# A change to a kernel

A Trainium2 kernel in raw Bass. Each change is traced through the code before it is run; then its result is given, and at the end why.

## The inputs

From the reference program:

~~~python
D_MODEL = 1024
BATCH = 1
SEQ = 256
DEPTH = 2
N_MEM = 256
N_MIXERS = 2
D_MIX = D_MODEL
XA_HEADS = 4
XA_HEAD_DIM = D_MODEL // 16
D_XA = XA_HEADS * XA_HEAD_DIM
D_TOK = D_MIX - D_XA
CONV_WIDTH = 3
ML_HEADS = 4
ML_HEAD_DIM = D_TOK // ML_HEADS
ML_CHUNK = 64
QK_CONV_WIDTH = 4
D_FF = 256 * int(math.ceil(8 * D_MODEL / 3 / 256))
LN_EPS = 1e-5
DEEPNORM_ALPHA = (2.0 * DEPTH) ** 0.25
DEEPNORM_BETA = (8.0 * DEPTH) ** -0.25
N_CONV_LAYERS = (DEPTH + 1) // 2
N_MLSTM_LAYERS = DEPTH // 2
D_IN_CONV = 3 * D_TOK + D_XA
D_IN_MLSTM = 4 * D_TOK + 2 * ML_HEADS + D_XA
DEPTH_2 = 1
CHUNK = 64
MAX_STREAM_CHUNKS = 64
POOL_WINDOWS = (2, 4, 8, 16)
POOL_GROUPS = len(POOL_WINDOWS)
D_POOL = D_MODEL // 2
POOL_GW = D_POOL // POOL_GROUPS
D_CONV = D_MODEL // 2
CONV_WIDTH_2 = 31
N_HEADS = 8
QK_NOPE = 64
QK_ROPE = 32
V_HEAD = 64
Q_LORA = 384
KV_LORA = 256
ROPE_THETA = 10000.0
Q_BLOCK = 128
N_BRANCH = 3
OFF_CONV = D_POOL
OFF_Q = OFF_CONV + 2 * D_CONV
N_EXPERTS = 16
def setup_inputs(seed=0):
    out = dict(first_inputs(seed))
    for name, value in second_inputs(seed + 1).items():
        if name != "x":
            out[name + "_2"] = value
    return out
def setup_inputs(seed=0):
    import zlib
    import numpy as np
    out = dict(_drawn_inputs(seed))
    spreads = {}
    factors = {'head_norm_g': 4.162,
     'b_gate_2': 2.727,
     'conv_b_2': 3.393,
     'conv_ln_g_2': 3.398,
     'conv_ln_b_2': 8.0,
     'q_norm_g_2': 8.0,
     'kv_norm_g_2': 4.369,
     'ln2_b_2': 2.796,
     'pool_scale_2': 5.841}
    for name, (base, spread) in spreads.items():
        noise = np.random.default_rng([zlib.crc32(name.encode()), seed]).standard_normal(out[name].shape)
        drawn = base * np.exp(spread * noise) if base else spread * noise
        out[name] = jnp.asarray(drawn.astype(out[name].dtype))
    for name, factor in factors.items():
        out[name] = (out[name] * factor).astype(out[name].dtype)
    return out
~~~

## The kernel

This version passes the check below. Parts that the changes do not touch are left out, as marked.

~~~python
import collections
import math
from contextlib import ExitStack
import numpy as np
import concourse.bass as bass
from concourse import mybir
from concourse.alu_op_type import AluOpType as ALU
D = 1024
T = 256
FF = 2816
NEXP = 16
NG = 4
# ... lines 13 to 17 left out
TILE = 2048
# ... lines 19 to 22 left out
    def ffn(gate, up, down, gi, ui, di, chunks, up0, late=None):
# ... lines 24 to 33 left out
    def rows(name, idx, blocks, n0, n1, step=2):
# ... lines 35 to 88 left out
    return tiles
def tile_width(t):
# ... lines 91 to 97 stand in the diff
    POFF[_n] = (_o, _o + _w)
    _o += _w
# ... lines 100 to 104 left out
FIXED = 4
RANKED = NEXP - FIXED
# ... lines 107 to 111 left out
KIND = (2, 0, 0, 0, 1, 2)
ROOM = 4 * [32] + [96] + 6 * [64] + 5 * [32]
# ... lines 114 to 120 stand in the diff
    return (v, n, j) == (0, JOBS - 1, 5)
def job_columns(n):
    return sorted({q for _, _, q in PIECES[n]})
# ... lines 124 to 137 left out
def expert_tiles(gated):
    order = []
# ... lines 140 to 156 left out
        self.sem, self.step, self.value, self.after, self.dry = sem, step, 0, {}, True
    def up(self, *events):
        self.value += self.step
        for event in events:
            self.after[event] = self.value
        return self.sem, self.step
    def at(self, *event):
        return self.sem, self.after.get(event, self.step) if self.dry else self.after[event]
# ... lines 165 to 167 left out
        self.after[event] = self.value
# ... lines 169 to 174 left out
    def wait_ge(self, sem, value):
        if self.met.get(id(sem), 0) < value:
            self.e.wait_ge(sem, value)
            self.met[id(sem)] = value
# ... lines 179 to 192 left out
    def tile(self, look=LOOK):
        self.upto(self.taken + look)
        self.taken += 1
# ... lines 196 to 212 left out
def blocks(ap, n):
    return ap.rearrange("p (b n) -> p b n", n=n)
# ... lines 215 to 217 left out
def part_cuts(t):
    kb = t[3] - t[2]
# ... lines 220 to 223 left out
    def __init__(self, ar, at=0):
        self.ar, self.at = ar, at
    def take(self, n):
        self.at += n
        assert self.at <= AR, self.at
        return self.ar[:, self.at - n:self.at]
def program(nc, A, out):
    f32, f32r, i32 = mybir.dt.float32, mybir.dt.float32r, mybir.dt.int32
    ACT = mybir.ActivationFunctionType
    X = mybir.AxisListType.X
    ctx = ExitStack()
    with ctx:
# ... lines 236 to 248 left out
        xe = nc.alloc_sbuf_tensor_at("xe", [128, 2, 8, T], f32, offset=xs_at)
# ... lines 250 to 252 left out
        hf = sb("hf", [128, 2, 2, T])
        hs_at = -(-nc.sbuf_base // 32) * 32
        hhi = sb("hhi", [128, 2, 2, T], f32r)
        hlo = sb("hlo", [128, 2, 2, T], f32r)
        hs = nc.alloc_sbuf_tensor_at("hs", [128, TILE], f32, offset=hs_at)
# ... lines 258 to 265 stand in the diff
        ve = sb("ve", [128, 2])
        rstd = sb("rstd", [128, 2])
# ... lines 268 to 275 left out
        def P(name, a=0, b=None):
            lo, hi = POFF[name]
            return par[:, lo + a:(hi if b is None else lo + b)]
        ident = P("ident")
        gbv = gb[:, :, :].rearrange("p a d -> p (a d)")
# ... lines 281 to 287 left out
        slot_in = [Signal(sem(f"s_slot{i}"), 16) for i in range(WSLOTS + len(ONCE))]
        late_in = [[Signal(sem(f"s_late{k}{i}"), 16) for i in range(4)] for k in range(2)]
        par_in, brow_in, pos_in, x_in, mem_in, p_in, gb_in, gbin_in, hn_in, out_in = [
# ... lines 291 to 294 left out
        router_in = Signal(sem("s_router"), 16)
# ... lines 296 to 305 left out
        etiles = [expert_tiles(v == 0) for v in range(PASSES)]
# ... lines 307 to 314 left out
        place = {}
# ... lines 316 to 334 left out
        arena = Arena(ar)
# ... lines 336 to 341 left out
        arena = Arena(ar)
# ... lines 343 to 364 left out
        arena = Arena(ar)
# ... lines 366 to 393 left out
        S = [up_wsum[:, 0:384], up_wsum[:, 384:768], tmp.rearrange("p s n -> p (s n)")[:, 0:384]]
# ... lines 395 to 398 left out
        sq = zc[:, :, 0:256]
        pTr = kT[:, 0, :, :]
        def held(i):
            return [hold[h * NS + i % NS][:, :] for h in range(2)]
# ... lines 403 to 408 stand in the diff
        wslots += [held(out2_0 + 2)[1], *held(out2_0 + 3), raw[slot[out2_0 + 1]][:, :], *held(m_ple)]
# ... lines 410 to 416 stand in the diff
        earlier = arena.take(128)
        allone = arena.take(128)
# ... lines 419 to 421 left out
        wr = blocks(arena.take(128), NEXP)
        rv = arena.take(32 * 6).rearrange("p (s t n) -> p s t n", s=6, t=2)
        aff, sel_r, s3, s4, oh2, desc = [rv[:, i, :, :] for i in range(6)]
        oh1 = arena.take(32).rearrange("p (t n) -> p t n", t=2)
        gk = arena.take(8).rearrange("p (t g) -> p t g", t=2)
        by_expert = arena.take(6 * 16).rearrange("p (s n) -> p s n", n=16)
        by_column = arena.take(6 * 16).rearrange("p (s n) -> p s n", n=16)
# ... lines 429 to 440 stand in the diff
        flag = arena.take(4)
# ... lines 442 to 446 left out
        xes = [xe[:, 0, :, :], blocks(r[:, :, :].rearrange("p t d -> p (t d)"), T)]
        pg = blocks(P("pool_w"), T)
        y_hi, y_lo = [z[:, :, :, :].rearrange("p s b n -> p (s b n)") for z in (hhi, hlo)]
        tok_hi, tok_lo = [z[:, :, :].rearrange("p b n -> p (b n)").rearrange("p (t d) -> p t d", t=2) for z in (mhi, mlo)]
# ... lines 451 to 465 left out
        def tensor(e):
# ... lines 467 to 469 left out
            def mm(o, l, rr, start, stop):
                return e.matmul(o, l, rr, start=start, stop=stop)
            def tr(o, i, n):
                return e.transpose(o, i, ident[0:n, 0:n])
            class Tile:
# ... lines 475 to 483 left out
                def used(self):
                    return ("tile", self.i)
            def claim(b, *key):
                if b in holder:
                    need.wait_ge(*emptied(holder[b]))
                holder[b] = key
                place[key] = bank_t[b]
                return bank_t[b]
            def bank(*key):
                st["bank"] += 1
                return claim((st["bank"] - 1) % 4, *key)
# ... lines 495 to 511 left out
            def pair(key, w, hi, lo, wait, m=128):
# ... lines 513 to 515 left out
                ins.then_inc(*pe.up(("bank", key), w.used()))
            def parted(key, w, wait):
                for j in range(2):
# ... lines 519 to 528 left out
                    ins.then_inc(*pe.up(("bank", (*key, j)), *([w.used()] if j else [])))
            def parted_early(key, w, wait):
# ... lines 531 to 542 left out
                for j in range(2):
                    ins[j].then_inc(*pe.up(("bank", (*key, j)), *([w.used()] if j else [])))
# ... lines 545 to 629 left out
            def turn_x(n, t, q):
                b = bank("turn", n, t, q)
                need.wait_ge(*dve.at("x", n, t, q))
                for k in range(4):
                    kb = 4 * q + k
                    ins = tr(b[:, 128 * k:128 * k + 128], x[:, t, 128 * kb:128 * kb + 128], 128)
                ins.then_inc(*pe.up(("bank", ("turn", n, t, q)), ("turned", n, t)))
            def turned(n, t):
                for q in range(2):
                    turn_x(n, t, q)
# ... lines 640 to 819 left out
            for i, wdt in ((0, 512), (1, 256)):
                w = Tile("w_uq_2", 512 * i)
                for t in range(2):
                    rows_of(w, t, mhi[:, 4:7, :], mlo[:, 4:7, :], 0, [(y[2 * t + i][:, 0:wdt], 0, wdt)], True, True,
                            lambda k: need.wait_ge(*dve.at("latT", 1, 1)), [[("uq", i), w.used()]] if t else ())
# ... lines 825 to 828 left out
            for t in range(2):
                rows_of(w, t, hhi[:, 0, :, :], hlo[:, 0, :, :], 0, [(y[2 * t + i][:, :], 512 * i, 512 * i + 512) for i in range(2)], True, True,
                        lambda k: need.wait_ge(*dve.at("latT", 1, 1)), [[("y", "ukv", t, 0)], [("y", "ukv", t, 1)] + ([w.used()] if t else [])])
            gate = {"n": 0}
            def gate_half():
# ... lines 834 to 839 left out
                ins.then_inc(*pe.up(("bank", ("gate", n, j, f)), *([w.used()] if f else [])))
            def project(name, hi, lo, wait, banks):
                for j in range(2):
# ... lines 843 to 846 left out
                    ins.then_inc(*pe.up(("projected", name, j), w.used()))
# ... lines 848 to 868 left out
            def turn_p(h):
# ... lines 870 to 873 left out
                ins.then_inc(*pe.up(("bank", ("pT", h))))
            def values(h):
# ... lines 876 to 881 left out
                need.wait_ge(*act.at("pT", h))
# ... lines 883 to 897 left out
            ins.then_inc(*pe.up(("bank", ("mean",))))
# ... lines 899 to 901 left out
            need.wait_ge(*act.at("sq"))
# ... lines 903 to 907 left out
            b = bank("rstd")
            need.wait_ge(*dve.at("dg"))
            mm(b[:, 0:256], ones, dg, True, True).then_inc(*pe.up(("bank", ("rstd",))))
            assert gate["n"] == 24
            project("mla_proj_2", mhi[:, 0:4, :], mlo[:, 0:4, :], lambda k: need.wait_ge(*dve.at("headsT", 1)),
                    [claim(4 + j, "y", "mla", j) for j in range(4)])
            project("conv_proj_2", mhi[:, 4:8, :], mlo[:, 4:8, :], lambda k: need.wait_ge(*dve.at("convT")),
                    [bank("convp", j) for j in range(4)])
            big_rows("out2", "w_out_2", 4, mhi, mlo, lambda j, k: need.wait_ge(*dve.at("merged", j)), tail=True)
            def affinities(t):
                if t == 0:
                    claim(4, "router")
# ... lines 920 to 929 stand in the diff
                b = place["pleg", c]
                i = enumber[0]["gate", 0, c]
                need.wait_ge(*slot_in[i_slot(0, i)].at("we", 0, i))
                w = blocks(wslots[i_slot(0, i)], T)
                for k in range(8):
                    if k == at:
                        step()
# ... lines 937 to 955 stand in the diff
                need.wait_ge(*pool.at("earlier"))
                mm(b[:, 0:16], earlier, oh1[:, 0, :], True, True)
                mm(b[:, 16:32], earlier, oh1[:, 1, :], True, False)
                mm(b[:, 16:32], allone, oh1[:, 0, :], False, True)
                mm(b[:, 32:48], allone, oh1[:, 0, :], True, False)
                mm(b[:, 32:48], allone, oh1[:, 1, :], False, True).then_inc(*pe.up(("bank", ("places",))))
            def spread():
                b = bank("placesT")
                need.wait_ge(*dve.at("columns"))
# ... lines 965 to 972 stand in the diff
                def weights_in(n, q, j, width=D):
                    i = enumber[v][n, q, j]
                    need.wait_ge(*slot_in[i_slot(v, i)].at("we", v, i))
# ... lines 976 to 985 stand in the diff
                            for z, src in enumerate((tok_hi, tok_lo)):
# ... lines 987 to 999 left out
                def up(n, j):
                    if j == 0:
                        claim(4 + 2 * (n % 2), "egate", v, n)
                        claim(5 + 2 * (n % 2), "eup", v, n)
                    out = [place["egate", v, n], place["eup", v, n]]
                    c0 = group_at(n)
                    ws = [(p0, p1, weights_in(n, q, j)) for p0, p1, q in PIECES[n]]
                    need.wait_ge(*s.act.at("gx", v, group_of(n), j))
                    for k in (2 * j, 2 * j + 1):
                        for z in range(2):
                            for p0, p1, w in ws:
                                ins = mm(out[z][p0:p1, :], xes[group_of(n) % 2][:, k, c0 + p0:c0 + p1], w[:, k % 2, 512 * z:512 * z + 512], k == 0, k == 7)
                    ins.then_inc(*s.pe.up(("used", v, n, j), *([("up", v, n)] if j == 3 else [])))
# ... lines 1013 to 1025 left out
                def down(n, i):
# ... lines 1027 to 1035 left out
                    ins.then_inc(*s.pe.up(("bank", ("ey", v, n, i)), ("used", v, n, j)))
# ... lines 1037 to 1115 left out
        def scalar(e):
            need = Need(e)
            def took(key):
                return ("empty", key)
# ... lines 1120 to 1134 left out
            def from_bank(key, o, i, *events, **k):
                need.wait_ge(*pe.at("bank", key))
                copy(o, i(place[key]), **k).then_inc(*act.up(took(key), *events))
# ... lines 1138 to 1182 left out
            def turned(n, t, qs=(0, 1)):
                for q in qs:
                    need.wait_ge(*pe.at("bank", ("turn", n, t, q)))
                    if n == 7:
                        need.wait_ge(*wlo_made.at(out2_0 + 2, len(part_cuts(tiles[out2_0 + 2])) - 2))
                        copy(xT7[:, 4 * q:4 * q + 4, 128 * t:128 * t + 128],
                             blocks(place["turn", n, t, q][:, :], 128)).then_inc(*act.up(took(("turn", n, t, q)), ("xT7", t, q)))
                        continue
                    copy(xhi[:, 4 * q:4 * q + 4, 128 * t:128 * t + 128],
                         blocks(place["turn", n, t, q][:, :], 128)).then_inc(*act.up(("xhi", n, q, t)))
# ... lines 1193 to 1420 left out
            for t in range(2):
# ... lines 1422 to 1427 left out
                copy(kf[:, t, :, 64:96], kr[:, t, :].unsqueeze(1).to_broadcast([128, 8, 32])).then_inc(*act.up(("kf", t)))
            gate = {"n": 0}
            def gate_half():
# ... lines 1431 to 1436 left out
                e.activation(gate_t[n][j][:, 256 * f:256 * f + 256], place["gate", n, j, f][:, 0:256], ACT.Identity if n else ACT.Sigmoid,
                             bias=P("b_gate", blk, blk + 1)).then_inc(*act.up(("gate", n, j), took(("gate", n, j, f))))
            def gate_sigmoid(n, j):
                o = gate_t[n][j]
                need.wait_ge(*act.at("gate", n, j))
                e.activation(o, o, ACT.Sigmoid).then_inc(*act.up(("gates", n, j)))
            for n in range(8):
                gate_half()
                if n == 1:
                    for i in range(2):
                        need.wait_ge(*pe.at("bank", ("poolw", i)))
                        for g in (2 * i, 2 * i + 1):
                            copy(mhi[:, g, :], place["poolw", i][:, 256 * (g % 2):256 * (g % 2) + 256],
                                 scale=P("pool_scale", g, g + 1)).then_inc(*act.up(("poolhi", i)))
# ... lines 1451 to 1478 left out
            need.wait_ge(*dve.at("centred"))
            e.activation(sq, ca, ACT.Square).then_inc(*act.up(("sq",)))
# ... lines 1481 to 1487 left out
            for k in range(4):
                e.activation(ca[:, k, :], ca[:, k, :], ACT.Silu, bias=P("conv_lb", k, k + 1),
                             scale=P("conv_g", k, k + 1)).then_inc(*act.up(("ca", k)))
# ... lines 1491 to 1500 left out
            e.dma_start(pTr, blocks(A["pT"][:, :], T)).then_inc(*p_in.up(("pT",)))
# ... lines 1502 to 1508 left out
            need.wait_ge(*p_in.at("pT"))
# ... lines 1510 to 1515 stand in the diff
            def embedded(t, n):
                from_bank(("ple", t, n), pp[:, t, 512 * n:512 * n + 512], flat, ("pp", t, n))
            def tokens(t):
                need.wait_ge(*dve.at("x", 7, t, 1))
                copy(tok_hi[:, t, :], x[:, t, :]).then_inc(*act.up(("tokhi", t)))
            def gate_part(c):
                need.wait_ge(*pe.at("bank", ("pleg", c)))
# ... lines 1523 to 1537 stand in the diff
                def gather(G):
                    w_ = 128 * len(group_jobs(G))
# ... lines 1540 to 1555 left out
                def take(n, i):
                    need.wait_ge(*s.pe.at("bank", ("ey", v, n, i)))
                    if n:
                        need.wait_ge(*s.pe.at("back", v, n - 1, i, 1))
                    copy(y_hi[:, 512 * i:512 * i + 512], place["ey", v, n, i][:, :]).then_inc(*s.act.up(("yhi", v, n, i)))
# ... lines 1561 to 1604 left out
        def vector(e):
            need = Need(e)
            def took(key):
                return ("empty", key)
# ... lines 1609 to 1621 left out
            def rest(lo, src, hi, event, scale=None):
                need.wait_ge(*act.at(*event))
                if scale is None:
                    return e.tensor_tensor(lo, src, hi.bitcast(f32), ALU.subtract)
                return e.scalar_tensor_tensor(out=lo, in0=src, scalar=scale, in1=hi.bitcast(f32), op0=ALU.mult, op1=ALU.subtract)
            def then(ins, *events):
                ins.then_inc(*dve.up(*events))
                need.wait_ge(*dve.now())
# ... lines 1630 to 1660 left out
                        then(e.tensor_tensor(corr[j], corr[j], place["up", f, c, j][:, 0:256], ALU.add), took(("up", f, c, j)))
# ... lines 1662 to 1673 left out
            def add(n, t, h, tag, half):
                y = place["y", tag, 2 * t + h]
                need.wait_ge(*pe.at("y", tag, t, h))
                alpha = ALPHA1 if n < 6 else ALPHA2
                e.scalar_tensor_tensor(out=half_of(r7 if n == 7 else r, t, h), in0=half_of(x, t, h), scalar=2 * alpha if half else alpha, in1=y[:, :],
                                       op0=ALU.mult, op1=ALU.add,
                                       accum_out=rsum[:, t, h:h + 1]).then_inc(*dve.up(("r", n, t, h), took(("y", tag, 2 * t + h))))
            def mean(n, t):
                need.wait_ge(*dve.at("r", n, t, 1))
                e.tensor_scalar(nmu[:, t:t + 1], rsum[:, t, 0:1], rsum[:, t, 1:2], -1.0 / D, ALU.add,
                                ALU.mult).then_inc(*dve.up(("nmu", n, t)))
            def sums(n, t, tag, half):
                add(n, t, 0, tag, half)
                add(n, t, 1, tag, half)
                mean(n, t)
            def centre(n, t, gbt, loaded):
                need.wait_ge(*loaded)
                need.wait_ge(*dve.at("nmu", n, t))
                e.scalar_tensor_tensor(out=x[:, t, :], in0=(r7 if n == 7 else r)[:, t, :], scalar=nmu[:, t:t + 1], in1=gbt[:, 0:D], op0=ALU.add,
                                       op1=ALU.mult).then_inc(*dve.up(("centred", n, t)))
            def variance(n, t):
                eps = 4 * LN_EPS if n in TWICE else LN_EPS
                need.wait_ge(*act.at("sq", n, t))
                e.tensor_scalar(ve[:, t:t + 1], dev[:, t:t + 1], 1.0 / D, eps, ALU.mult, ALU.add).then_inc(*dve.up(("ve", n, t)))
            def scaled(n, t, gbt, dst=x):
                need.wait_ge(*dve.at("centred", n, t))
                need.wait_ge(*pool.at("rstd", n, t))
                for h in range(2):
                    sums_too = {} if dst is x else {"accum_out": rsum[:, t, h:h + 1]}
                    e.scalar_tensor_tensor(out=half_of(dst, t, h), in0=half_of(x, t, h), scalar=rstd[:, t:t + 1],
                                           in1=gbt[:, D + 512 * h:D + 512 * h + 512], op0=ALU.mult, op1=ALU.add,
                                           **sums_too).then_inc(*dve.up(("x", n, t, h), ("r", n + 0.5, t, h)))
            def turned(n, t, qs=(0, 1)):
                for q in qs if n != 7 else ():
                    rest(xlo[:, 4 * q:4 * q + 4, 128 * t:128 * t + 128], blocks(place["turn", n, t, q][:, :], 128),
                         xhi[:, 4 * q:4 * q + 4, 128 * t:128 * t + 128],
                         ("xhi", n, q, t)).then_inc(*dve.up(("xT", n, q, t), took(("turn", n, t, q))))
            def layer_norm(n, tag, half, loaded, fill=(), opening=False):
# ... lines 1712 to 1750 left out
                    ins = e.tensor_scalar(ang[:, t, :], P("invf"), posf[:, t:t + 1], None, ALU.mult)
# ... lines 1752 to 1822 left out
                        ins = e.tensor_scalar(gs[:, i, :], b[32 * i:32 * i + 4, 0:256], P("b_gates", 0, 1)[32 * i:32 * i + 4], None,
                                              ALU.add)
# ... lines 1825 to 1893 left out
            layer_norm(1, ("ffn", 0), True, gb_in.at("gb", 0), [lambda: w.tile(1), lambda: w.tile(1)])
# ... lines 1895 to 1898 left out
            layer_norm(3, ("ffn", 1), True, gb_in.at("gb", 2), [lambda: w.tile(1)], opening=True)
            ffn(2, True)
            layer_norm(4, ("ffn", 2), True, gb_in.at("gb", 3), [lambda: w.tile(1)])
# ... lines 1902 to 2012 left out
            for n in range(8):
                gate_half()
                if n == 1:
                    for g in range(4):
                        rest(mlo[:, g, :], place["poolw", g // 2][:, 256 * (g % 2):256 * (g % 2) + 256], mhi[:, g, :], ("poolhi", g // 2),
                             P("pool_scale", g, g + 1)).then_inc(*dve.up(("poolT", g), *([took(("poolw", g // 2))] if g % 2 else [])))
# ... lines 2019 to 2026 left out
            def scores(h):
                i = h % 3
                need.wait_ge(*pe.at("bank", ("scores", h)))
                need.wait_ge(*pe.at("bank", ("pT", h - 3) if h > 2 else ("poolw", 1)))
# ... lines 2031 to 2047 left out
            need.wait_ge(*pe.at("bank", ("mean",)))
            e.tensor_tensor(ca, ca, place["mean",][:, 0:256].unsqueeze(1).to_broadcast([128, 4, 256]),
                            ALU.subtract).then_inc(*dve.up(("centred",), took(("mean",))))
# ... lines 2051 to 2062 left out
            need.wait_ge(*pe.at("bank", ("rstd",)))
            need.wait_ge(*dve.at("centred"))
            e.tensor_tensor(ca, ca, place["rstd",][:, 0:256].unsqueeze(1).to_broadcast([128, 4, 256]),
                            ALU.mult).then_inc(*dve.up(("normed",), took(("rstd",))))
            rest(mlo[:, 4:8, :], ca, mhi[:, 4:8, :], ("convhi",)).then_inc(*dve.up(("convT",)))
# ... lines 2068 to 2073 left out
            for i in range(2):
# ... lines 2075 to 2081 left out
                for j in (2 * i, 2 * i + 1):
                    rest(mlo[:, 2 * j:2 * j + 2, :], mgb[:, 2 * j:2 * j + 2, :], mhi[:, 2 * j:2 * j + 2, :],
# ... lines 2084 to 2093 stand in the diff
                then(e.tensor_reduce(m_, src, X, ALU.max))
                then(e.tensor_tensor(oh, src, m_.unsqueeze(2).to_broadcast([128, 2, n]), ALU.is_equal))
                need.wait_ge(*pool.at("desc"))
                then(e.tensor_tensor(oh, oh, dd, ALU.mult))
# ... lines 2098 to 2104 stand in the diff
                e.tensor_tensor(pr[:, :, 0:3], sg4[:, :, 0:3], sg4[:, :, 1:4], ALU.add)
                e.tensor_tensor(pr[:, :, 3:5], sg4[:, :, 0:2], sg4[:, :, 2:4], ALU.add)
                then(e.tensor_tensor(pr[:, :, 5:6], sg4[:, :, 0:1], sg4[:, :, 3:4], ALU.add))
                then(e.tensor_reduce(gsc.rearrange("p t g -> p (t g)"), pr, X, ALU.max))
# ... lines 2109 to 2126 left out
            def placing(first_jobs):
                b = place["places",]
                need.wait_ge(*pe.at("bank", ("places",)))
                posm = by_expert[:, 0:2, :]
                then(e.scalar_tensor_tensor(out=posm, in0=blocks(b[:, 0:32], 16), scalar=1e4, in1=oh1, op0=ALU.add, op1=ALU.mult))
                e.tensor_copy(by_expert[:, 4, :], b[:, 32:48])
                then(e.tensor_scalar(posm, posm, 1e4, None, ALU.subtract))
                need.wait_ge(*pool.at("desc"))
# ... lines 2135 to 2140 stand in the diff
                     took(("places",)))
                square = [128, RANKED, RANKED]
                then(e.tensor_tensor(order, key.unsqueeze(1).to_broadcast(square), key.unsqueeze(2).to_broadcast(square), ALU.is_gt))
                then(e.tensor_reduce(rank, order, X, ALU.add))
                then(e.tensor_tensor(order, rank.unsqueeze(1).to_broadcast(square), slot_row[:, 0:RANKED].unsqueeze(2).to_broadcast(square),
                                     ALU.is_equal))
                for s0, s1, event in ((4, 6, "counted"), (0, 4, "columns")):
# ... lines 2148 to 2153 left out
                    if event == "counted":
# ... lines 2155 to 2158 left out
                        e.tensor_scalar(flag[:, 1:2].bitcast(i32), flag[:, 0:1], 0.5, None, ALU.is_gt).then_inc(*dve.up(("flag",)))
# ... lines 2160 to 2162 left out
            def experts(v, s, part=range(JOBS + 1), amid=None):
# ... lines 2164 to 2197 left out
                def take(n, i):
                    need.wait_ge(*s.act.at("yhi", v, n, i))
                    c0, c1 = 512 * i, 512 * i + 512
                    e.tensor_tensor(y_lo[:, c0:c1], place["ey", v, n, i][:, :], y_hi[:, c0:c1].bitcast(f32),
                                    ALU.subtract).then_inc(*s.dve.up(("ysplit", v, n, i), took(("ey", v, n, i))))
                def add(n, i):
                    if n == JOBS - 1 and v in (0, PASSES - 1):
                        return
                    for t in range(2):
                        need.wait_ge(*s.pe.at("back", v, n, i, t))
                        xa = half_of(x, t, i)
                        if n or v > 1:
                            need.wait_ge(*s.dve.at("added", t, *((v, n - 1) if n else (v - 1, JOBS - 1)), i))
                        elif v:
                            need.wait_ge(*s.dve.at("added", t))
                        else:
                            need.wait_ge(*dve.at("token", t))
                            need.wait_ge(*pe.at("turned", 7, t))
                        if v == 0 and n == max(GATE_AT):
                            need.wait_ge(*dve.at("enriched", t))
                        if n or v:
                            ins = e.tensor_tensor(xa, xa, place["back", v, n, i, t][:, :], ALU.add)
                        else:
                            ins = e.scalar_tensor_tensor(out=xa, in0=xa, scalar=ALPHA2, in1=place["back", v, n, i, t][:, :], op0=ALU.mult, op1=ALU.add)
                        ins.then_inc(*s.dve.up(("added", t), ("added", t, v, n, i), took(("back", v, n, i, t))))
# ... lines 2223 to 2266 left out
                for n in part:
# ... lines 2268 to 2284 left out
                    if n < JOBS:
                        gated(n)
# ... lines 2287 to 2295 stand in the diff
                need.wait_ge(*dve.at("flag"))
                e.reg_load(reg, flag[0:1, 1:2].bitcast(i32))
# ... lines 2298 to 2339 left out
        def gpsimd(e):
            need = Need(e)
            def then(ins, *events):
                ins.then_inc(*pool.up(*events))
                need.wait_ge(*pool.now())
            def rstd_of(n, t):
                need.wait_ge(*dve.at("ve", n, t))
                e.tensor_tensor(rstd[:, t:t + 1], ve[:, t:t + 1], mhalf[:, 0:1], ALU.pow).then_inc(*pool.up(("rstd", n, t)))
# ... lines 2348 to 2364 left out
            e.affine_select(out=sel, in_=sel, compare_op=ALU.not_equal, fill=1.0, base=0, pattern=[[-1, 4], [0, 128]],
                            channel_multiplier=1).then_inc(*pool.up(("sel",)))
# ... lines 2367 to 2370 left out
            def weights(h):
                need.wait_ge(*act.at("decay", h))
                for c in (0, 256):
                    ins = e.affine_select(out=wt[:, h, c:c + 128], in_=wt[:, h, c:c + 128], compare_op=ALU.is_ge, fill=0.0, base=0,
                                          pattern=[[1, 128]], channel_multiplier=-1)
# ... lines 2376 to 2401 left out
            for n in range(16):
# ... lines 2403 to 2414 stand in the diff
            for i, step in enumerate((64, 96, 32)):
# ... lines 2416 to 2425 left out
            then(e.affine_select(out=roomT, in_=roomT, compare_op=ALU.not_equal, fill=96.0, base=-4, pattern=[[0, 1]],
                                 channel_multiplier=1))
            then(e.affine_select(out=roomT, in_=roomT, compare_op=ALU.is_ge, fill=32.0, base=10, pattern=[[0, 1]],
                                 channel_multiplier=-1))
# ... lines 2430 to 2435 stand in the diff
            pool.mark("end")
# ... lines 2437 to 2444 left out
        def sync(e):
# ... lines 2446 to 2454 left out
            def load_expert(v, i, late=None):
                n, q, j = etiles[v][i]
                at, g = i_slot(v, i), eplace[v, i]
                if late is not None:
                    c0, c1 = LATE[late:late + 2]
                    e.dma_start(wslots[at][:, c0:c1], A["we"][bass.ds(rows_of[q] + 128 * j, 128), c0:c1] if q in rows_of else
                                A["we"][0:128, c0:c1]).then_inc(*late_in[late][job_columns(n).index(q)].up(("late", late, q)))
                    return
# ... lines 2463 to 2471 stand in the diff
                    need.wait_ge(*(over if v_ else main).pe.at("used", v_, *[etiles[v_][i_][m] for m in (0, 2)]))
                elif wslot_after[turn_of[g]] is None:
                    need.wait_ge(*pe.at("bank", ("rstd",)))
                elif wslot_after[turn_of[g]][0] == "norm":
                    need.wait_ge(*dve.at("centred", 7, 1))
                    need.wait_ge(*act.at("sq", 7, 1))
                elif wslot_after[turn_of[g]][0] == "raw":
# ... lines 2479 to 2494 left out
                if halved(v, n, j):
                    e.dma_start(wslots[at][:, 0:LATE[0]], src[:, 0:LATE[0]]).then_inc(*slot_in[at].up(("we", v, i)))
                else:
                    e.dma_start(wslots[at], src).then_inc(*slot_in[at].up(("we", v, i)))
# ... lines 2499 to 2524 left out
            for i in range(4, len(etiles[0])):
                if i == EARLY_SLOTS:
                    need.wait_ge(*dve.at("merged", 3))
                    e.dma_start(wr, blocks(A["wr"][:, :], NEXP)).then_inc(*router_in.up(("router",)))
                load_expert(0, i)
# ... lines 2530 to 2536 stand in the diff
                s.mark("end")
# ... lines 2538 to 2556 left out
        for engine in (tensor, scalar, vector, gpsimd, sync):
# ... lines 2558 to 2560 left out
        with nc.Block() as block:
            @block.sync
            def _(e):
                sync(e)
            @block.scalar
            def _(e):
                scalar(e)
            @block.vector
            def _(e):
                vector(e)
            @block.gpsimd
            def _(e):
                gpsimd(e)
            @block.tensor
            def _(e):
                tensor(e)
def feature_major(a):
    a = np.asarray(a)
    n = a.shape[-1] // 128
    a = a.reshape(-1, n, 128).transpose(2, 1, 0)
    return a.reshape(128, -1)
# ... lines 2582 to 2584 left out
def lay_out(inputs):
# ... lines 2586 to 2597 left out
    up = a["exp_w_up_2"][0].reshape(NEXP, 4, 2, 128, D).transpose(0, 1, 3, 2, 4).reshape(NEXP, 4, 128, 2 * D)
# ... lines 2599 to 2601 left out
    def put(name, v):
        lo, hi = POFF[name]
        par[:v.shape[0], lo:hi] = v.reshape(v.shape[0], -1)
# ... lines 2605 to 2611 left out
    put("pool_scale", feature_major(a["pool_scale_2"][0]))
    put("q_g", feature_major(a["q_norm_g_2"][0]))
    put("kv_g", feature_major(a["kv_norm_g_2"][0]))
    put("pool_w", np.ascontiguousarray(a["pool_w_2"][0].transpose(1, 0, 2)))
    put("ident", np.eye(128, dtype=np.float32))
    mask = np.zeros((128, 384), np.float32)
# ... lines 2618 to 2623 stand in the diff
    g = [a["ln_g"][l, j] for l in range(2) for j in range(3)] + [a["ln_in_g_2"], a["ln1_g_2"][0], a["ln2_g_2"][0]]
    b = [a["ln_b"][l, j] for l in range(2) for j in range(3)] + [a["ln_in_b_2"], a["ln1_b_2"][0], a["ln2_b_2"][0]]
    ln = np.stack([np.concatenate([p, q]) for p, q in zip(g, b)])
    rows = np.concatenate([a["b_gates"][0], a["router_bias_2"], a["head_norm_g"][0].reshape(-1)])[None, :]
# ... lines 2628 to 2634 left out
    wr = a["w_router_2"].reshape(8, 128, NEXP).transpose(1, 0, 2).reshape(128, -1)
# ... lines 2636 to 2650 left out
~~~

## The check

Each version is built for the chip and then run in the instruction-level simulator with its race detector on. The run must end, and the outputs must be finite and agree with the reference within bounds. A version can fail by a data race, a semaphore race, a deadlock, NaN or inf, wrong values, a read of memory that it has not written, or a refusal by the build. The simulator fills memory that was never written with NaN and refuses most reads of bytes that still belong to an earlier tile.

## Change 1, to the kernel above

~~~diff
--- before.py
+++ after.py
@@ -91,7 +91,7 @@
     return (t[3] - t[2]) * (t[5] - t[4])
 PARAMS = [("conv_w", 18), ("qkconv", 48), ("conv_dw", 124), ("conv_b", 4), ("conv_g", 4), ("conv_lb", 4),
           ("b_gate", 24), ("pool_scale", 4), ("q_g", 3), ("kv_g", 2), ("pool_w", 512),
-          ("ident", 128), ("mask", 384), ("invf", 16), ("b_gates", 1)]
+          ("ident", 128), ("mask", 384), ("invf", 16), ("b_gates", 1), ("ln1_b", 8)]
 POFF = {}
 _o = 0
 for _n, _w in PARAMS:
@@ -114,7 +114,7 @@
 JOBS, PASSES = len(PIECES), 8
 WSLOTS = 15
 LATE = (2 * 512, 3 * 512, 4 * 512)
-ONCE = (0, 1, 15, 16)
+ONCE = (0, 1, 7, 16, 17)
 EARLY_SLOTS = 7
 EROWS = 768
 def halved(v, n, j):
@@ -258,8 +258,10 @@
         gb = sb("gb", [128, 2, D])
         par = sb("par", [128, NPAR])
         brow = sb("brow", [128, 24])
+        kv_at = -(-nc.sbuf_base // 32) * 32
         kT = sb("kT", [128, 2, 2, T])
         vm = sb("vm", [128, 2, 2, T])
+        kv = nc.alloc_sbuf_tensor_at("kv", [128, TILE], f32, offset=kv_at)
         rsum = sb("rsum", [128, 2, 2])
         nmu = sb("nmu", [128, 2])
         dev = sb("dev", [128, 2])
@@ -403,6 +405,7 @@
         m_ple = out2_0 + 4
         pp = blocks(held(out2_0 + 2)[0], D)
         r7 = blocks(raw[slot[out2_0 + 1]][:, :], D)
+        xTc = hf[:, :, :, :].rearrange("p a b n -> p (a b n)").rearrange("p (k n) -> p k n", n=128)
         xT7 = blocks(raw[slot[out2_0 + 2]][:, :], T)
         wslots = [xe[:, 1, :, :].rearrange("p b n -> p (b n)")] + [ar[:, TILE * i:TILE * (i + 1)] for i in range(4)]
         wslots += held(out2_0 + 1) + [raw[slot[i]][:, :] for i in (out2_0 + 3, m_ple)]
@@ -410,7 +413,7 @@
         wslot_after = [None] * 5 + [("tile", out2_0 + 1)] * 2 + [("raw", out2_0 + 3), ("raw", m_ple)]
         wslot_after += [("tile", out2_0 + 2), ("tile", out2_0 + 3), ("tile", out2_0 + 3), ("norm", 7), ("tile", m_ple), ("tile", m_ple)]
         assert len(wslots) == len(wslot_after) == WSLOTS
-        wslots += [xe[:, 0, :, :].rearrange("p b n -> p (b n)"), r[:, :, :].rearrange("p t d -> p (t d)"), gbv, hs[:, :]]
+        wslots += [xe[:, 0, :, :].rearrange("p b n -> p (b n)"), r[:, :, :].rearrange("p t d -> p (t d)"), kv[:, :], gbv, hs[:, :]]
         arena = Arena(ar, 4 * TILE)
         sel16 = vm[:, :, :, :].rearrange("p a b n -> p (a b n)")[0:16].rearrange("p (q n) -> p q n", n=64)
         hTb = kT[:, :, :, :].rearrange("p a b n -> p a (b n)").rearrange("p a (k n) -> p a k n", n=128)
@@ -429,12 +432,16 @@
         wgt = by_expert[:, 2:4, :]
         posq, wgtq = by_column[:, 0:2, :], by_column[:, 2:4, :]
         key, rank = arena.take(RANKED), arena.take(RANKED)
-        order = arena.take(RANKED * RANKED).rearrange("p (r e) -> p r e", e=RANKED)
+        order_ = arena.take(RANKED * RANKED)
+        order = order_.rearrange("p (r e) -> p r e", e=RANKED)
+        wrb = order_[:, 0:128].rearrange("p (k n) -> p k n", n=NEXP)
+        cbw = by_expert[:, 4, :]
         picked_ = hf[:, :, :, :].rearrange("p a b n -> p (a b n)")
         first_row = arena.take(16).bitcast(i32)
         room = arena.take(16)
         roomT = arena.take(1)[0:16]
         excess = arena.take(16)
+        cbias = excess
         posT = arena.take(T)[0:16]
         posvT = arena.take(T)[0:16]
         posv = arena.take(32).rearrange("p (t n) -> p t n", t=2)
@@ -920,10 +927,23 @@
                 b = place["router",]
                 need.wait_ge(*router_in.at("router"))
                 for k in range(8):
-                    need.wait_ge(*act.at("xT7", t, k // 4))
-                    ins = mm(b[:, 16 * t:16 * t + 16], xT7[:, k, 128 * t:128 * t + 128], wr[:, k, :], k == 0, k == 7)
-                if t:
-                    ins.then_inc(*pe.up(("bank", ("router",))))
+                    need.wait_ge(*act.at("xTc" if t else "xT7", t, k // 4))
+                    rows_t = xTc[:, k, :] if t else xT7[:, k, 0:128]
+                    ins = mm(b[:, 16 * t:16 * t + 16], rows_t, wr[:, k, :], k == 0, k == 7)
+                ins.then_inc(*pe.up(("affine", t), *([("bank", ("router",))] if t else [])))
+            def shift():
+                b = bank("cbias")
+                need.wait_ge(*pool.at("allone"))
+                need.wait_ge(*dve.at("cbw"))
+                mm(b[:, 0:16], allone, cbw, True, True).then_inc(*pe.up(("bank", ("cbias",))))
+            def turn_centred():
+                for q in range(2):
+                    b = bank("turnc", q)
+                    need.wait_ge(*dve.at("centred", 7, 1))
+                    for k in range(4):
+                        kb = 4 * q + k
+                        ins = tr(b[:, 128 * k:128 * k + 128], x[:, 1, 128 * kb:128 * kb + 128], 128)
+                    ins.then_inc(*pe.up(("bank", ("turnc", q))))
             def gate_part(c, t, at=None, step=None):
                 if t == 0:
                     claim((7, 4, 6, 4)[c], "pleg", c)
@@ -937,19 +957,21 @@
                     ins = mm(b[:, 256 * t:256 * t + 256], xT7[:, k, 128 * t:128 * t + 128], w[:, k, :], k == 0, k == 7)
                 if t:
                     ins.then_inc(*pe.up(("bank", ("pleg", c)), ("used", 0, "gate", c)))
+            shift()
             turned(7, 0)
             w = Tile("ple_proj_2")
             def embedded(t, n):
                 b = bank("ple", t, n)
                 rows_of(w, t, hhi[:, 0, :, :], hlo[:, 0, :, :], 0, [(b[:, :], 512 * n, 512 * n + 512)], True, True,
                         lambda k: need.wait_ge(*dve.at("pT")), [[("bank", ("ple", t, n))] + ([w.used()] if t and n else [])])
+            affinities(0)
+            turn_centred()
+            affinities(1)
             embedded(0, 0)
             embedded(0, 1)
-            affinities(0)
-            turned(7, 1)
-            affinities(1)
             embedded(1, 0)
             embedded(1, 1)
+            turned(7, 1)
             def placing():
                 b = bank("places")
                 need.wait_ge(*dve.at("chosen"))
@@ -965,8 +987,8 @@
                 for t in range(2):
                     ins = tr(b[0:16, 128 * t:128 * t + 128], posq[:, t, :], 128)
                 ins.then_inc(*pe.up(("bank", ("placesT",))))
-            gate_part(0, 0)
-            gate_part(0, 1, 2, placing)
+            gate_part(0, 0, 2, placing)
+            gate_part(0, 1)
             def experts(v, s):
                 def job(n):
                     return JOBS * v + n
@@ -976,10 +998,10 @@
                     return blocks(wslots[i_slot(v, i)], width)
                 def gather(G, parts=range(4)):
                     need.wait_ge(*s.dve.at("pick", v, G))
-                    for t in range(2):
-                        need.wait_ge(*dve.at("token", t))
                     w_ = 128 * len(group_jobs(G))
                     for q in parts:
+                        for t in range(2):
+                            need.wait_ge(*dve.at("token", t, q // 2))
                         b = bank("gather", v, G, q)
                         for k in range(2):
                             c = 128 * (2 * q + k)
@@ -1510,6 +1532,7 @@
             copy(hhi[:, 0, :, :], pTr).then_inc(*act.up(("pThi",)))
             w.rows(4, tail=True)
             square(7, 0)
+            from_bank(("cbias",), cbias, lambda b: b[:, 0:16], ("cbias",))
             turned(7, 0)
             square(7, 1)
             w.tile(1)
@@ -1523,15 +1546,22 @@
                 if c:
                     need.wait_ge(*dve.at("opened", c - 1))
                 e.activation(pg, blocks(place["pleg", c][:, :], T), ACT.Sigmoid).then_inc(*act.up(took(("pleg", c)), ("pg", c)))
+            def turn_centred():
+                need.wait_ge(*act.at("sq", 7, 1))
+                for q in range(2):
+                    from_bank(("turnc", q), xTc[:, 4 * q:4 * q + 4, :], lambda b: blocks(b[:, :], 128), ("xTc", 1, q))
+            turn_centred()
+            need.wait_ge(*pe.at("affine", 0))
+            e.activation(aff[:, 0, :], place["router",][:, 0:16], ACT.Sigmoid).then_inc(*act.up(("aff", 0)))
+            tokens(0)
+            need.wait_ge(*dve.at("logits"))
+            e.activation(aff[:, 1, :], aff[:, 1, :], ACT.Sigmoid).then_inc(*act.up(("aff", 1)))
             embedded(0, 0)
-            tokens(0)
+            tokens(1)
             embedded(0, 1)
-            turned(7, 1)
-            need.wait_ge(*pe.at("bank", ("router",)))
-            e.activation(aff, blocks(place["router",][:, 0:32], 16), ACT.Sigmoid).then_inc(*act.up(("aff",), took(("router",))))
             embedded(1, 0)
             embedded(1, 1)
-            tokens(1)
+            turned(7, 1)
             normed(7)
             gate_part(0)
             def experts(v, s):
@@ -2084,10 +2114,36 @@
                          ("mergedhi", j)).then_inc(*dve.up(("merged", j)))
             rest(hlo[:, 0, :, :], pTr, hhi[:, 0, :, :], ("pThi",)).then_inc(*dve.up(("pT",)))
             w.rows(4, tail=True)
-            layer_norm(7, "out2", False, gb_in.at("gb", 6), [lambda: w.tile(1)])
-            def tokens(*ts):
-                for t in ts:
-                    rest(tok_lo[:, t, :], x[:, t, :], tok_hi[:, t, :], ("tokhi", t)).then_inc(*dve.up(("token", t)))
+            def shift():
+                need.wait_ge(*router_in.at("router"))
+                then(e.tensor_tensor(wrb, wr, P("ln1_b").unsqueeze(2).to_broadcast([128, 8, NEXP]), ALU.mult))
+                e.tensor_reduce(cbw, wrb.rearrange("p k n -> p n k"), X, ALU.add).then_inc(*dve.up(("cbw",)))
+            def logits():
+                need.wait_ge(*act.at("cbias"))
+                need.wait_ge(*act.at("aff", 0))
+                need.wait_ge(*pool.at("rstd", 7, 1))
+                need.wait_ge(*pe.at("bank", ("router",)))
+                e.scalar_tensor_tensor(out=aff[:, 1, :], in0=place["router",][:, 16:32], scalar=rstd[:, 1:2], in1=cbias, op0=ALU.mult,
+                                       op1=ALU.add).then_inc(*dve.up(("logits",), took(("router",))))
+            sums(7, 0, "out2", False)
+            centre(7, 0, gbv, gb_in.at("gb", 6))
+            variance(7, 0)
+            shift()
+            scaled(7, 0, gbv)
+            add(7, 1, 0, "out2", False)
+            add(7, 1, 1, "out2", False)
+            mean(7, 1)
+            centre(7, 1, gbv, gb_in.at("gb", 6))
+            variance(7, 1)
+            for q in range(2):
+                need.wait_ge(*pe.at("bank", ("turnc", q)))
+            scaled(7, 1, gbv)
+            w.tile(1)
+            logits()
+            def tokens(h):
+                for t in range(2):
+                    c = slice(512 * h, 512 * h + 512)
+                    rest(tok_lo[:, t, c], x[:, t, c], tok_hi[:, t, c], ("tokhi", t)).then_inc(*dve.up(("token", t, h), ("token", t)))
             def first_max(oh, src, n, *events):
                 m_ = small[:, 0:2]
                 dd = desc[:, :, 0:n]
@@ -2098,7 +2154,8 @@
                 then(e.tensor_reduce(m_, oh, X, ALU.max))
                 then(e.tensor_tensor(oh, dd, m_.unsqueeze(2).to_broadcast([128, 2, n]), ALU.is_equal), *events)
             def route():
-                need.wait_ge(*act.at("aff"))
+                for t in range(2):
+                    need.wait_ge(*act.at("aff", t))
                 need.wait_ge(*brow_in.at("brow"))
                 then(e.tensor_tensor(sel_r, aff, brow[:, 8:24].unsqueeze(1).to_broadcast([128, 2, 16]), ALU.add))
                 sg4 = sel_r.rearrange("p t (g n) -> p (t g) n", n=4)
@@ -2135,6 +2192,7 @@
                 need.wait_ge(*pool.at("slot"))
                 then(e.tensor_copy(by_column[:, 0:2, 0:FIXED], by_expert[:, 0:2, RANKED:NEXP]), ("fixed",))
                 first_jobs()
+                tokens(1)
                 shares()
                 e.tensor_copy(by_column[:, 2:6, 0:FIXED], by_expert[:, 2:6, RANKED:NEXP]).then_inc(*dve.up(("kept",)))
                 then(e.scalar_tensor_tensor(out=key, in0=b[:, 32:32 + RANKED], scalar=16.0, in1=desc[:, 0, 0:RANKED], op0=ALU.mult, op1=ALU.add),
@@ -2287,9 +2345,8 @@
                     if n == max(GATE_AT):
                         enriched()
             first_jobs = lambda: experts(0, main, None)
+            route()
             tokens(0)
-            route()
-            tokens(1)
             placing(first_jobs)
             reg = e.alloc_register("flag_dve")
             def load_flag():
@@ -2403,12 +2460,12 @@
                 e.memset(by_expert[:, 5, n:n + 1], float(EROWS * n))
                 ins = e.memset(desc[:, :, n:n + 1], 16.0 - n)
             ins.then_inc(*pool.up(("desc",)))
+            e.memset(allone, 1.0).then_inc(*pool.up(("allone",)))
             for t in range(2):
                 rstd_of(7, t)
             then(e.memset(earlier, 1.0))
-            then(e.affine_select(out=earlier, in_=earlier, compare_op=ALU.is_gt, fill=0.0, base=0, pattern=[[1, 128]],
-                                 channel_multiplier=-1))
-            e.memset(allone, 1.0).then_inc(*pool.up(("earlier",)))
+            e.affine_select(out=earlier, in_=earlier, compare_op=ALU.is_gt, fill=0.0, base=0, pattern=[[1, 128]],
+                            channel_multiplier=-1).then_inc(*pool.up(("earlier",)))
             e.iota(slot_i[:, 0:128], [[1, 128]], base=0, channel_multiplier=0)
             then(e.iota(slot_i[:, 128:129], [[0, 1]], base=0, channel_multiplier=1))
             e.tensor_copy(slot_row, slot_i[:, 0:128])
@@ -2430,6 +2487,7 @@
             then(e.affine_select(out=roomT, in_=roomT, compare_op=ALU.is_ge, fill=32.0, base=-4, pattern=[[0, 1]],
                                  channel_multiplier=1))
             pool.mark("roomT")
+            need.wait_ge(*pe.at("used", 0, *[etiles[0][ONCE[2]][m] for m in (0, 2)]))
             then(e.memset(sel16, 0.0))
             e.affine_select(out=sel16, in_=sel16, compare_op=ALU.not_equal, fill=1.0, base=0, pattern=[[-1, 16], [0, 64]],
                             channel_multiplier=1).then_inc(*pool.up(("sel16",)))
@@ -2463,9 +2521,11 @@
                 if g in ONCE[0:2]:
                     need.wait_ge(*pe.at("bank", ("rstd",)))
                 elif g == ONCE[2]:
+                    need.wait_ge(*dve.at("pT"))
+                elif g == ONCE[3]:
                     for t in range(2):
                         need.wait_ge(*dve.at("x", 7, t, 1))
-                elif g == ONCE[3]:
+                elif g == ONCE[4]:
                     need.wait_ge(*pe.at("tile", m_ple))
                 elif turn_of[g] >= WSLOTS:
                     v_, i_ = esequence[ring[turn_of[g] - WSLOTS]]
@@ -2530,7 +2590,7 @@
             for late in range(2):
                 for i in range(len(etiles[0]) - len(job_columns(JOBS - 1)), len(etiles[0])):
                     load_expert(0, i, late)
-            n, _, j = etiles[0][ONCE[2]]
+            n, _, j = etiles[0][ONCE[3]]
             need.wait_ge(*pe.at("used", 0, n, j))
             e.dma_start(gbv, A["ln"][8:9, :].broadcast_to((128, 2 * D))).then_inc(*last_in.up(("gb", 8)))
             for s in (*raw_in, *slot_in):
@@ -2618,6 +2678,7 @@
     mask[0:64, 64:128] = -1e30
     mask[0:64, 128 + 192:384] = -1e30
     put("mask", mask)
+    put("ln1_b", feature_major(a["ln1_b_2"][0]))
     put("b_gates", gate_columns(a["b_gates"][0][None, :])[0])
     invf = np.power(np.float32(10000.0), -np.arange(0, 32, 2, dtype=np.float32) / np.float32(32))
     put("invf", np.tile(invf.astype(np.float32), (128, 1)))
~~~

### Trace

1. The hunks, in order:
 - `PARAMS` gains `("ln1_b", 8)`.
 - `ONCE` becomes five entries.
 - `kv` aliases `kT` and `vm`.
 - `xTc` is a view of `hf`.
 - `wslots` gains `kv`.
 - `wrb`, `cbw` and `cbias` alias `order_`, `by_expert[:,4]` and `excess`.
 - Tensor: `affinities` reads `xTc` for t=1 and signals `("affine", t)`. `shift` and `turn_centred` are new, the embeddings move, `placing` moves into `gate_part(0, 0)`, and gather waits on token halves.
 - Scalar: `cbias` copy, `turn_centred`, and the sigmoid split by t.
 - Vector: `layer_norm(7)` is written out with `shift` and `logits`, and tokens are split by halves.
 - Pool: `allone` comes earlier, and `sel16` gains a wait.
 - Sync: the `ONCE` indices are renumbered.
 - Host: `put("ln1_b", ...)`.

2. Size of `kv`. `kT` and `vm` are each [128,2,2,256] fp32, 4096 bytes per partition. `TILE` is 2048 fp32, 8192 bytes. With `kv_at` aligned to 32, the alias covers exactly both tensors. `PAR` grows by 32 bytes only.

3. Are the slots still numbered consistently? `WSLOTS` 15 plus five gives indices 15 to 19: `xe[:,0]`, `r`, `kv`, `gbv`, `hs`. Sync waits: `ONCE[2]` on `dve.at("pT")`, `ONCE[3]` on x 7, `ONCE[4]` on `("tile", m_ple)`. `gbv` is index 18, which is `ONCE[3]`, and the later `gbv` load uses `etiles[0][ONCE[3]]`. The numbering agrees.

4. Can the `kv` load overwrite live data? `pTr` lives in `kT`. Its Scalar reader is `copy(hhi..., pTr)` with event `pThi`, and Vector's `rest(hlo..., pTr, ...)` waits on that before signalling `pT`. `vm` feeds the memory attention values and later the merge, and Vector issues the `pT` subtraction after the merge. Later, `sel16` in `vm` waits on `pe.at("used", 0, ...)` of tile `ONCE[2]`, so the load and its matmuls precede the memset. The exact job of tile 7 is in left-out lines, so the `hTb` reuse is not decided by print.

5. Mathematics of the centred route. `centre` leaves x = (r - mu)*g, and `scaled` would give x*rstd + b. `logits` computes `place["router"][:,16:32] * rstd[:,1:2] + cbias`. `wrb` is wr*ln1_b over [128,8,16]. The reduction over k leaves [128,16], and `allone` as stationary sums over partitions and broadcasts to all rows. `feature_major` gives [128,8] in the same k order as `wr`. The ninth LN row is ln2, the eighth (n=7) is ln1, so the bias is the right one. The values are right.

6. Who writes the new names before they are read? `wrb` has 128 columns inside the 144 of `order_`. `wr` is waited by `router_in`. `cbw` is signalled before PE's `shift`, which also waits for `allone`. `cbias` is written by Scalar and `logits` waits `act.at("cbias")`. `placing` overwrites `by_expert[:,4]` only after the `places` bank, later on PE than `shift`. Older occupants of these arena columns are not printed.

7. `xTc` has 8*128 = 1024 columns, all of `hf`. `picked_` aliases it. `route` needs `aff 1`, which needs `logits`, which needs the `("bank", ("router",))` of `affinities(1)`. The PE reads therefore end before routing.

8. Is there a wait cycle? Vector's `scaled(7,1)` waits for `turnc`. PE issues `turn_centred` after `affinities(0)`, which needs `xT7` half 0, which comes from `scaled(7,0)`. Scalar reaches `square(7,1)` after `turned(7,0)`. Nothing printed on that path needs `scaled(7,1)`. Whether `Tile("ple_proj_2")` waits in its constructor is left out. Vector's `w.tile(1)` now follows the `turnc` wait, while PE's embeddings follow both turns. The printed order has no cycle.

9. Token reuse. `tok_hi` overlays `mhi`, which out2 reads. Scalar's `tokens(0)` follows the `turnc` copies, which follow out2 in PE order. Gather part q reads columns in half q//2 and waits `("token", t, q // 2)`, so that split is sound. Old `embedded(0,0)` is not needed for it.

10. The router bank. `affinities(0)` does `claim(4, "router")` and writes `b[:, 0:16]`, signalling `("affine", 0)`. `affinities(1)` writes `b[:, 16:32]` of the same bank 4, all 128 partitions. Scalar reads `place["router",][:, 0:16]` after `pe.at("affine", 0)`. What keeps that read away from the t=1 matmuls? PE's waits in `affinities(1)` are `router_in` and `act.at("xTc", 1, k // 4)`, nothing on `aff`.

11. Trip by trip. Scalar issues the `turnc` copies: q=0 signals `xTc 1 0`, q=1 signals `xTc 1 1`. Only then does it issue the sigmoid on bank 4. PE starts k=0 of t=1 once `xTc 1 0` arrives, k=4 at `xTc 1 1`, and runs to k=7. The sigmoid waits only for the t=0 signal, long met. So the read and the matmul writes k=4..7 become ready at the same signal, and neither waits for the other. The earlier kernel read both halves after `("bank", ("router",))`, which is signalled at t=1; that guard is gone for half 0.

12. Do disjoint columns save it? No: the Trainium skill's PSUM page says a TensorE write and a ScalarE read in one bank and quadrant collide even at disjoint columns, and asks for guarding by bank rather than address. `logits` does wait for `act.at("aff", 0)`, so Vector against Scalar is closed, but PE against Scalar is not. The t=1 start flag clears bits, not the data of half 0, so without a collision the values would survive.

13. Other banks. `cbias`, `turn` and `turnc` rotate over banks 0 to 3. The fifth claim reuses `cbias`'s bank and waits on its `took`. The `pleg` claim of bank 7 is later, and `placing` uses a rotating bank inside `gate_part(0,0)`. These close.

14. Weighing. Space, values, slots and waits hold on the printed lines. The open item is the unordered Scalar read and PE write in PSUM bank 4, lined up in time by the `xTc` signals. The remaining doubt is whether the detector counts disjoint columns of one bank. The forecast is a PSUM bank conflict, reported as a data race.

Verdict before the run: it fails with a data race (chance of passing: 29 in 100).

### Result

The version failed with a data race.

~~~text
PsumBankConflict: PSUM bank conflict (core 0): PE WRITE(psy0) and the earlier Activation READ(psy0) both use PSUM bank 4, partitions 0-31, and nothing orders them: the earlier instruction is Activation instruction #1066 and engine PE is only synchronized with Activation instructions through #1064.
Prior Instruction I-7654 : ACT Activation out=[dt.float32@ar_set+8837:[[10500, 128], [1, 16]]] in=[dt.float32@psy0_set:[[512, 128], [1, 16]], 0, 1, 0] func=ActivationFunctionType.Sigmoid  update:S[s_act]++1
Current Instruction I-20552 :  PE Matmult wait:S[s_act]>=604 out=[dt.float32@psy0_set+16:[[512, 128], [1, 16]]] in=[dt.float32@ar_set+8709:[[10500, 128], [1, 16]], dt.float32@hf_set:[[1024, 128], [1, 128]]] start_tensor_calc=True stop_tensor_calc=False tile_size=(128, 128) tile_position=(0, 0) 
~~~

## Trying a fix

Step 11 found it: Activation #1066 is the sigmoid on `place["router",]`; the matmul at `psy0_set+16` waits only for `xTc`, through #1064. It needs `aff` 0. The same rewrite dropped the PE's only `xT7` t=1 wait, which `gate_part(0, 1)` inherited; that is restored.

~~~diff
--- before.py
+++ after.py
@@ -926,4 +926,6 @@
                     claim(4, "router")
                 b = place["router",]
+                if t:
+                    need.wait_ge(*act.at("aff", 0))
                 need.wait_ge(*router_in.at("router"))
                 for k in range(8):
@@ -955,4 +957,5 @@
                     if k == at:
                         step()
+                    need.wait_ge(*act.at("xT7", t, k // 4))
                     ins = mm(b[:, 256 * t:256 * t + 256], xT7[:, k, 128 * t:128 * t + 128], w[:, k, :], k == 0, k == 7)
                 if t:
~~~

The first wait puts every t=1 router matmul after the Scalar read of bank 4. That sigmoid needs only `affine` 0 and the `turnc` banks, both issued earlier on PE, so no cycle forms. The `xT7` wait follows `turned(7, 1)` on PE and closes the second gap. The doubt left is the reuse of `kT` and `vm` by tile 7, whose job is not printed, and anything later that the first fault hid. Chance of passing: 77 in 100.

The patched version passed the check.

The pass confirms the two waits together; the `xT7` wait was not run alone, nor the patched version on a chip. The patch cures the race, giving up t=1 matmuls that overlap the sigmoid. Placing the sigmoid before `turn_centred()` on Scalar looks workable in place of the first wait only; it was not run. "needs only `affine` 0 and the `turnc` banks" omits `act.at("sq", 7, 1)`, a signal of Scalar's own earlier square, and `w.tile(1)` ahead of it on Scalar, whose `upto` is left out; the pass shows that no deadlock follows. "PE's only `xT7` t=1 wait" holds for the printed lines; the left-out lines could hold another.

## Why change 1 failed

The deciding rule is the Trainium skill's PSUM page: two engines must be kept apart by bank and quadrant, even at disjoint columns. Before the change, one sigmoid read both halves behind `("bank", ("router",))`. On a chip, overlapping accesses would raise `PSUM_COLLISION` and the read could return wrong data, so the harm is real; not run. The lost `xT7` wait is likely a second race, not run alone.

The trace in hindsight. The forecast before the run was right. Steps 10 to 12 decided it: one bank, a read waiting for `("affine", 0)`, no wait on `aff`, and the bank rule.

Step 11 names only "the matmul writes k=4..7"; all eight t=1 matmuls are unordered against the sigmoid, and the message caught k=0.

Step 14 says that waits "hold on the printed lines". They do not: `gate_part(0, 1)` reads half 1 of `xT7` with no printed wait for Scalar's copy. The patched version adds it.

The result settles the doubt about disjoint columns. Steps 4, 6 and 8 rested partly on left-out lines; the patched version, which keeps those parts, supports them in the simulator.

To carry over. When one PSUM read is split so that part starts earlier, check every access that another engine can still make to that bank in the same quadrants, whatever its columns. When a reader is switched to another buffer, check which later readers relied on its old wait.
